# A change to a kernel

A Trainium2 kernel in Tile for eight cores. Each change is traced through the code before it is run; then its result is given, and at the end why.

## The inputs

From the reference program:

~~~python
D_MODEL = 2048
BATCH = 1
SEQ = 256
DEPTH = 2
SB_HEADS = 8
SB_HEAD_DIM = 128
SB_WIDTH = SB_HEADS * SB_HEAD_DIM
QUERY_BLOCK = 128
SSM_WIDTH = D_MODEL // 4
SSM_GROUP = 16
SSM_GROUPS = SSM_WIDTH // SSM_GROUP
SSM_STATE = 64
SCAN_CHUNK = 128
DT_MIN = 1e-3
DT_MAX = 1e-1
MEM_TOKENS = 256
MEM_HEADS = 4
MEM_HEAD_DIM = 128
MEM_WIDTH = MEM_HEADS * MEM_HEAD_DIM
N_BRANCHES = 3
IN_WIDTH = 3 * SB_WIDTH + SSM_WIDTH + MEM_WIDTH + N_BRANCHES * D_MODEL
D_FF = ((8 * D_MODEL + 3 * 256 - 1) // (3 * 256)) * 256
DN_ALPHA = (2 * DEPTH) ** 0.25
DN_BETA = (8 * DEPTH) ** -0.25
LN_EPS = 1e-5
kernel_name = "hybrid_sb_s5_mem_deepnorm"
~~~

The reference program's inputs, by name, type and shape, before any split over the cores:

~~~text
x: bfloat16 [1, 256, 2048]
mem: bfloat16 [1, 256, 2048]
w_in: bfloat16 [2, 2048, 10240]
b_in: bfloat16 [2, 10240]
sb_w_out: bfloat16 [2, 1024, 2048]
ssm_lambda_re: bfloat16 [2, 32, 64]
ssm_lambda_im: bfloat16 [2, 32, 64]
ssm_log_dt: bfloat16 [2, 32]
ssm_b_re: bfloat16 [2, 32, 64, 16]
ssm_b_im: bfloat16 [2, 32, 64, 16]
ssm_c_re: bfloat16 [2, 32, 16, 64]
ssm_c_im: bfloat16 [2, 32, 16, 64]
ssm_d: bfloat16 [2, 512]
ssm_w_glu: bfloat16 [2, 512, 1024]
ssm_w_out: bfloat16 [2, 512, 2048]
mem_w_kv: bfloat16 [2, 2048, 1024]
mem_w_out: bfloat16 [2, 512, 2048]
w_o: bfloat16 [2, 2048, 2048]
ln1_g: bfloat16 [2, 2048]
ln1_b: bfloat16 [2, 2048]
ffn_w_gate_up: bfloat16 [2, 2048, 11264]
ffn_w_down: bfloat16 [2, 5632, 2048]
ln2_g: bfloat16 [2, 2048]
ln2_b: bfloat16 [2, 2048]
~~~

## The kernel

This version passes the check below. Parts that the changes do not touch are left out, as marked.

~~~python
from contextlib import ExitStack
import concourse.bass as bass
import concourse.tile as tile
from concourse import mybir
BF = mybir.dt.bfloat16
F32 = mybir.dt.float32
I32 = mybir.dt.int32
AL = mybir.AluOpType
AF = mybir.ActivationFunctionType
X = mybir.AxisListType.X
ALL = ("core_a", "core_b", "hbm")
GROUPS = [list(range(8))]
D = 2048
ALPHA = 4.0 ** 0.25
EPS = 1e-5
FF = 5632
FFC = 704
TWO_PI = 6.2831845
INV_2PI = 0.15915494309189535
MAGIC = 12582912.0
SCALE = 128.0 ** -0.5
def input_shard_spec():
# ... lines 23 to 39 left out
def kernel(tc, ins, outs):
    nc = tc.nc
    V, S, PE, G, SP = nc.vector, nc.scalar, nc.tensor, nc.gpsimd, nc.sync
# ... lines 43 to 54 left out
    ):
        ctx = ExitStack()
        EN = mybir.EngineType
        ctx.enter_context(tc.manual_schedule(engines={EN.PE, EN.DVE, EN.Activation}))
        bulk = []
        DEPTH = 3
        def load1(dst, src):
            i = SP.dma_start(out=dst, in_=src)
            if len(bulk) >= DEPTH:
                tc.add_manual_dep(
                    i.ins, bulk[-DEPTH].ins.name,
                    mybir.DependencyInfo(mybir.DependencyClass.Sync, mybir.DependencyReason.DATA),
                    reason="few loads in flight",
                )
            bulk.append(i)
        def load(dst, src, step=None):
            n = dst.shape[1]
            step = step or n
            for k in range(0, n, step):
                load1(dst[:, k:k + step], src[:, k:k + step])
        RING = 32
        opened = []
        def exchange(dst, src, stream, **pattern):
            exchanges([(dst, src)], stream, **pattern)
        def exchanges(pairs, stream, **pattern):
            with tc.collective(replica_groups=GROUPS, shared_outs=[d for d, _ in pairs],
                               sems=2 * len(pairs) if opened else RING, stream=stream) as cc:
                opened.append(cc)
                incs = [cc.remote_dma_broadcast_einops(d, s, remote_sem=cc.sems[2 * i], local_sem=cc.sems[2 * i + 1], **pattern)
                        for i, (d, s) in enumerate(pairs)]
                for i, (d, s) in enumerate(pairs):
                    cc.wait_inc(cc.sems[2 * i + 1], nc.gpsimd.remote_dma_broadcast_local_sem_inc, acquire_for_writing=[s])
                    cc.wait_inc(cc.sems[2 * i], incs[i], acquire=[d])
        def acc(name="acc"):
            return pacc.tile([128, 512], F32, name=name, tag="acc")
        boot = wp.tile([128, 3, 4096], BF, name="boot", tag="wdn")
        memT = boot[:, 0, :].rearrange("p (r k t) -> p r k t", r=8, k=16)
        own = ap.tile([64, D], BF, name="own", tag="hbuf")
        for h in range(2):
            load1(own[h * 16:h * 16 + 16, :], ins["x"][0, bass.ds(pid * 16 + 128 * h, 16), :])
        load1(own[32:64, :], ins["mem"][0])
        ident = cp.tile([128, 128], BF, name="ident")
        G.memset(ident[:], 1.0)
        G.affine_select(out=ident[:], in_=ident[:], pattern=[[-1, 128]], compare_op=AL.is_equal,
                        fill=0.0, base=0, channel_multiplier=1)
        mth = cp.tile([128, 128], F32, name="mth")
        G.memset(mth[:], 1.0)
        G.affine_select(out=mth[:], in_=mth[:], pattern=[[-1, 128]], compare_op=AL.is_gt,
                        fill=-1.0, base=0, channel_multiplier=1)
        jvi = cp.tile([128, 42], I32, name="jvi")
        G.iota(jvi[:, 0:9], pattern=[[1, 9]], base=0, channel_multiplier=0)
        G.iota(jvi[:, 9:42], pattern=[[1, 33]], base=-1, channel_multiplier=0)
        jv = cp.tile([128, 42], F32, name="jv")
        same = cp.tile([128, 16, 8], F32, name="same")
        G.memset(same[:], 1.0 / D)
        G.affine_select(out=same[:], in_=same[:], pattern=[[-8, 16], [0, 8]], compare_op=AL.is_ge,
                        fill=0.0, base=0, channel_multiplier=1)
        G.affine_select(out=same[:], in_=same[:], pattern=[[8, 16], [0, 8]], compare_op=AL.is_ge,
                        fill=0.0, base=7, channel_multiplier=-1)
        erow = cp.tile([1, 129], F32, name="erow")
        G.memset(erow[:, 0:128], 1.0)
        G.memset(erow[:, 128:129], 4.0 * EPS)
        nhalf = cp.tile([128, 1], F32, name="nhalf")
        V.memset(nhalf[:], -0.5)
        ones = cp.tile([128, 1], F32, name="ones")
        V.memset(ones[:], 1.0)
        warm = cp.tile([128, 1], F32, name="warm")
        S.activation(warm[:], ones[:], AF.Exp)
        W = [dict(), dict()]
        def win(l):
            return ins["w_in"][l].rearrange("(k p) e -> p k e", p=128)
        def load_u(l):
            t = W[l]["u"] = wp.tile([128, 16, 64], BF, name="wu", tag="wu")
            load(t[:], win(l)[:, :, bass.ds(pid * 64 + 3072, 64)])
        def load_qkv(l, which):
            if "qkv" not in W[l]:
                W[l]["qkv"] = wp.tile([128, 3, 16, 128], BF, name="wqkv", tag="wqkv")
            for t in which:
                load(W[l]["qkv"][:, t], win(l)[:, :, bass.ds(pid * 128 + 1024 * t, 128)], 8)
        def load_kv(l):
            t = W[l]["kv"] = wp.tile([128, 16, 128], BF, name="wkv", tag="wkv")
            load(t[:], ins["mem_w_kv"][l].rearrange("(p k) e -> p k e", k=16))
        def load_qm(l):
            t = W[l]["qm"] = wp.tile([128, 16, 128], BF, name="wqm", tag="wqm")
            load(t[:], win(l)[:, :, bass.ds(head * 128 + 3584, 128)], 8)
        def load_gate(l, b):
            t = W[l][f"g{b}"] = wp.tile([128, 16, 256], BF, name=f"wg{b}", tag=f"wg{b}")
            load(t[:], win(l)[:, :, bass.ds(pid * 256 + 4096 + 2048 * b, 256)], 4)
        def load_small(l):
            w = W[l]
            blk = ap.tile([128, 40, 256], BF, name="wsmall", tag="hbuf")
            w["glu"] = blk[0:64, 0:8, :]
            glu = ins["ssm_w_glu"][l].rearrange("(r p) e -> p r e", p=64)
            load(blk[0:64, 0:8, 0:128], glu[:, :, bass.ds(head * 128, 128)])
            load(blk[0:64, 0:8, 128:256], glu[:, :, bass.ds(head * 128 + 512, 128)])
            w["sb"] = blk[:, 8:16, :]
            load(w["sb"], ins["sb_w_out"][l].rearrange("(k p) e -> p k e", p=128), 4)
            w["mem"] = blk[:, 20:24, :]
            load(w["mem"], ins["mem_w_out"][l].rearrange("(k p) e -> p k e", p=128))
            w["ssm"] = blk[:, 16:20, :]
            load(w["ssm"], ins["ssm_w_out"][l].rearrange("(k p) e -> p k e", p=128))
            w["o"] = blk[:, 24:40, :].rearrange("p (j n) e -> p j (n e)", j=2)
            for j in range(2):
                for n in range(0, D, 1024):
                    load1(w["o"][:, j, n:n + 1024], ins["w_o"][l][j * 128:j * 128 + 128, n:n + 1024])
        def load_gu(l, blocks, parts=(0, 1)):
            src = ins["ffn_w_gate_up"][l].rearrange("(k p) e -> p k e", p=128)
            for b in blocks:
                if b < 2:
                    for i in parts:
                        n = ("gate", "up")[i]
                        t = W[l][f"{n}{b}"] = wp.tile([128, 16, 256], BF, name=f"w{n}{b}", tag=("wga", "wg")[b] + str(i))
                        load(t[:], src[:, :, bass.ds(pid * FFC + FF * i + 256 * b, 256)], 4)
                else:
                    t = W[l]["gu2"] = wp.tile([128, 16, 384], BF, name="wgu2", tag="wqkv")
                    for i in range(2):
                        load(t[:, :, 192 * i:192 * i + 192], src[:, :, bass.ds(pid * FFC + FF * i + 512, 192)], 4)
        def load_down(l):
            t = W[l]["down"] = wp.tile([128, 6, D], BF, name="wdown", tag="wdn")
            src = ins["ffn_w_down"][l]
            for i in range(5):
                for n in range(0, D, 1024):
                    load1(t[:, i, n:n + 1024], src[i * 128:i * 128 + 128, n:n + 1024])
            load1(t[0:64, 5, :], src[640:704, :])
        P = [dict(), dict()]
        srow = cp.tile([4, 2 * 128 + 2], BF, name="srow")
        brow = boot[0:4, 1, :].rearrange("p (i c) -> p i c", i=2)
        cn = cp.tile([64, 2, 2, 2, 64], BF, name="cn")
        prow = boot[32:34, 1, 0:1536].rearrange("l (r p) -> l r p", r=12)
        col = cp.tile([128, 24], F32, name="col")
        lnp = cp.tile([128, 4, 2, 256], BF, name="lnp")
        LN = ("ln1_g", "ln2_g", "ln1_b", "ln2_b")
        def load_ssm_params():
            for i, n in enumerate(("ssm_lambda_re", "ssm_lambda_im")):
                S.dma_start(out=srow[:, i * 128:i * 128 + 128], in_=ins[n].rearrange("l (q g) p -> (l q) (g p)", q=2))
            S.dma_start(out=srow[:, 256:258], in_=ins["ssm_log_dt"].rearrange("l (q g) -> (l q) g", q=2))
            for i, n in enumerate(("ssm_b_re", "ssm_b_im")):
                S.dma_start(out=brow[:, i], in_=ins[n].rearrange("l (q g) p c -> (l q) (g p c)", q=2))
            for i, n in enumerate(("ssm_c_re", "ssm_c_im")):
                S.dma_start(out=cn[:, i, :, 0, :], in_=ins[n].rearrange("l g c p -> (g c) l p"))
        def load_params():
            b_in = ins["b_in"]
            SP.dma_start(out=prow[:, 0, 0:64], in_=b_in[:, bass.ds(pid * 64 + 3072, 64)])
            SP.dma_start(out=prow[:, 1:4, :], in_=b_in[:, 0:3072].rearrange("l (t p) -> l t p", t=3)[:, :, bass.ds(pid * 128, 128)])
            SP.dma_start(out=prow[:, 5:11, :].rearrange("l (b j) p -> l b (j p)", b=3),
                        in_=b_in[:, 4096:10240].rearrange("l (b p) -> l b p", b=3)[:, :, bass.ds(pid * 256, 256)])
            SP.dma_start(out=prow[:, 4, :], in_=b_in[:, bass.ds(head * 128 + 3584, 128)])
            SP.dma_start(out=prow[:, 11, 0:64], in_=ins["ssm_d"][:, :])
        def load_ln():
            for i, n in enumerate(LN):
                for l in range(2):
                    src = ins[n][l].rearrange("(c f) -> c f", c=8).unsqueeze(0).to_broadcast([16, 8, 256])
                    G.dma_start(out=lnp[:, i, l, :], in_=src)
                    P[l][n] = lnp[:, i, l]
        def load_xr():
            for h in range(2):
                xa[h] = ap.tile([128, 256], BF, name="xr", tag=f"xa{h}")
                src = ins["x"][0, bass.ds(pid * 16 + 128 * h, 16), :].rearrange("t (c f) -> (t c) f", c=8)
                G.dma_start(out=xa[h][:], in_=src)
        def prep_params():
            t = ptr.tile([128, 1024], BF, name="prt", tag="tr")
            for r in range(12):
                n = 64 if r in (0, 11) else 128
                PE.transpose(t[0:n, 2 * r:2 * r + 2], prow[:, r, 0:n], ident[32:34, 32:34])
            S.copy(col[0:64, :], t[0:64, 0:24])
            S.copy(col[64:128, 2:22], t[64:128, 2:22])
            G.tensor_scalar(col[:, 10:22], col[:, 10:22], 0.5, None, AL.mult)
            c = lambda r, l, n=128: col[0:n, 2 * r + l:2 * r + l + 1]
            for l in range(2):
                P[l].update(b_u=c(0, l, 64), b_q=c(1, l), b_k=c(2, l), b_v=c(3, l), b_qm=c(4, l), d=c(11, l, 64),
                            b_g=[[c(5 + 2 * b + j, l) for j in range(2)] for b in range(3)])
        pw = cp.tile([128, 3, 4, 9], F32, name="pw")
        cs = cp.tile([128, 2, 4, 42], F32, name="cs")
        sinS = cp.tile([128, 2, 4, 33], F32, name="sinS")
        bb = cp.tile([128, 2, 4, 16], F32, name="bb")
        mg = cp.tile([128, 4, 9], F32, name="mg")
        shared = {"pf": "mt2", "turns": "mt0", "tag": "me0", "tbg": "me1", "tav": "apt0", "tbv": "apt1",
                  "bd": "mt1"}
        f = lambda nm, shape, dt=F32: tp.tile(shape, dt, name=f"sp_{nm}", tag=shared.get(nm, f"sp_{nm}"), bufs=1)
        tables = {}
        def table_tiles(l, E):
            sw = tp.tile([128, 2, 2, 8, 64], BF, name="sw", tag="part", bufs=1)
            bd = f("bd", [128, 2, 2, 2, 64], BF)
            ck = cp.tile([128, 2, 2, 9, 64], BF, name="ck", tag="s_ck")
            decay = cp.tile([128, 2, 2, 17], F32, name="decay", tag="s_decay")
            tables[l] = sw, bd, ck, decay
            for t in (sw, ck, bd, decay):
                E.memset(t[:], 0.0)
        def prep_scalars():
            drow = f("drow", [4, 2, 64], BF)
            V.tensor_copy(drow[:], srow[:, 256:258].unsqueeze(2).to_broadcast([4, 2, 64]))
            t = ptr.tile([128, 1024], BF, name="srt", tag="tr")
# ... lines 247 to 265 left out
            def wrap(x):
                n = tp.tile([128, 4, 42], F32, name="sp_wr", tag="ath0", bufs=1)
                n = n[:, :, 0:x.shape[2]]
                V.tensor_scalar(n, x, MAGIC, None, AL.add)
                V.tensor_scalar(n, n, MAGIC, None, AL.subtract)
                V.tensor_sub(x, x, n)
# ... lines 272 to 314 left out
        def prep_tables(l):
            p = P[l]
            L = slice(2 * l, 2 * l + 2)
# ... lines 318 to 321 left out
            p["decay"] = decay
            def cplx(E, nm, dst, n, xr, xi, ar_, ai_, op):
                ta, tb = f("ta" + nm, [128, 2, 9, 16]), f("tb" + nm, [128, 2, 9, 16])
                E.tensor_tensor(ta[:, :, 0:n], xr, ar_, AL.mult)
                E.tensor_tensor(tb[:, :, 0:n], xi, ai_, AL.mult)
                for g in range(2):
                    for q in range(2):
                        c0 = (2 * q + g) * 16
                        E.tensor_tensor(dst[g * 64:g * 64 + 64, q, :, c0:c0 + 16],
                                        ta[g * 64:g * 64 + 64, q, 0:n], tb[g * 64:g * 64 + 64, q, 0:n], op)
            pk = lambda i, n: pw[:, i, L, 0:n].unsqueeze(3).to_broadcast([128, 2, n, 16])
            ex = lambda a, n: a.unsqueeze(2).to_broadcast([128, 2, n, 16])
            br_, bi_ = ex(bb[:, 0, L], 8), ex(bb[:, 1, L], 8)
            cplx(G, "g", sw[:, :, 0], 8, br_, bi_, pk(0, 8), pk(1, 8), AL.subtract)
            cplx(G, "g", sw[:, :, 1], 8, br_, bi_, pk(1, 8), pk(0, 8), AL.add)
            if l == 0:
                V.tensor_copy(cn[:, :, :, 1, :], cn[:, :, :, 0, :])
            cc_ = f("cc", [128, 2, 2, 16])
            for r in range(2):
                ct = ptr.tile([128, 1024], BF, name="ct", tag="tr")
# ... lines 342 to 346 left out
            cr_, ci_ = ex(cc_[:, 0], 9), ex(cc_[:, 1], 9)
            cplx(V, "v", ck[:, :, 0], 9, cr_, ci_, pk(0, 9), pk(1, 9), AL.subtract)
            yield
            cplx(V, "v", ck[:, :, 1], 9, cr_, ci_, pk(2, 9), pk(0, 9), AL.subtract)
# ... lines 351 to 357 left out
            wt = cp.tile([128, 16, 128], BF, name="wt", tag="s_wt")
            for hh in range(2):
                tps = ptr.tile([128, 1024], BF, name="wtp", tag="tr")
# ... lines 361 to 374 left out
            kp = cp.tile([128, 4, 64], BF, name="kp", tag="s_kp")
# ... lines 376 to 378 left out
            p["kp"] = kp
        def XT(xT, k):
            return xT[:, :, (k % 2) * 8 + k // 2, :]
        def gather_inputs():
            t = ptr.tile([128, 1024], BF, name="xt", tag="tr")
# ... lines 384 to 386 left out
            tm = ptr.tile([128, 1024], BF, name="mt", tag="tr")
            for k in range(16):
                PE.transpose(tm[:, k * 32:k * 32 + 32], own[32:64, k::16], ident[32:64, 32:64])
            xs = ap.tile([128, 2, 256], BF, name="xs", tag="kvs")
            for h, copy in enumerate((V.tensor_copy, S.copy)):
                copy(xs[:, h].rearrange("p (k t) -> p k t", k=16),
                     t[:, 0:512].rearrange("p (k h t) -> p h k t", k=16, h=2)[:, h])
            xT = boot[:, 2, :].rearrange("p (r f) -> p r f", r=8)
            ms = ap.tile([128, 512], BF, name="ms", tag="hm")
            S.copy(ms[:], tm[:, 0:512])
            exchanges([(xT, xs[:].rearrange("p h f -> p (h f)")), (memT.rearrange("p r k t -> p r (k t)"), ms[:])],
                      "x", repeat="R p f -> S p R f")
            return [xT.rearrange("p r (h k t) -> p h r k t", h=2, k=16)[:, h] for h in range(2)]
        xa = [None, None]
        class MemKV:
            def __init__(s, l):
                s.l = l
            def mm(s):
                ps = acc("kvps")
                for k in range(16):
                    PE.matmul(ps[:, 0:256], W[s.l]["kv"][:, k, :], memT[:, :, k, :], start=k == 0, stop=k == 15)
                mine = ap.tile([128, 256], BF, name="kvm", tag="lxo")
                S.copy(mine[:], ps[:, 0:256])
                s.every = ap.tile([128, 8, 256], BF, name="kva", tag=("recv", "xT0")[s.l], bufs=s.l + 1)
                exchange(s.every[:], mine[:], "kv", repeat="R p f -> S p R f")
            def sel(s):
                l = s.l
                sel = ap.tile([128, 2, 256], BF, name="kvs", tag="kvs")
                V.tensor_copy(sel[:, 0:1, :], s.every[:, bass.ds(head, 1), :])
                V.tensor_copy(sel[:, 1:2, :], s.every[:, bass.ds(head + 4, 1), :])
                km = cp.tile([128, 256], BF, name=f"km{l}")
                G.tensor_copy(km[:], sel[:, 0, :])
                vm = cp.tile([128, 2, 128], BF, name=f"vm{l}")
                t = ptr.tile([128, 1024], BF, name="vmt", tag="tr")
                for b in range(2):
                    PE.transpose(t[:, b * 128:(b + 1) * 128], sel[:, 1, b * 128:(b + 1) * 128], ident[:])
                S.copy(vm[:].rearrange("p a b -> p (a b)"), t[:, 0:256])
                P[l]["km"], P[l]["vm"] = km, vm
        class Layer:
            def __init__(s, l):
                s.l, s.w, s.p = l, W[l], P[l]
                s.kT = ap.tile([128, 256], BF, name="kT", tag="kT")
                s.vn = ap.tile([128, 2, 128], BF, name="vn", tag="vn")
                s.last = None
        class Mix:
            def __init__(s, L, h, xT):
                s.L, s.l, s.h, s.xT, s.p, s.w = L, L.l, h, xT, L.p, L.w
                s.out = ap.tile([128, 256], BF, name="mixo", tag=f"mixo{h}")
                s.gt = ap.tile([128, 3, 2, 128], BF, name="gt", tag=f"gt{h}")
            def t(s, nm, shape, dt=F32):
                return tp.tile(shape, dt, name=nm, tag=nm, bufs=1)
            def th(s, nm, shape, dt=F32):
                return tp.tile(shape, dt, name=nm, tag=f"{nm}{s.h}", bufs=1)
            def u(s):
                s.u2 = u2 = tp.tile([128, 128], BF, name="u2", tag=f"u2{s.h}", bufs=1)
                ups = acc("ups")
                for k in range(16):
                    PE.matmul(ups[0:64, 0:128], s.w["u"][:, k, :], XT(s.xT, k), start=k == 0, stop=k == 15)
                S.activation(u2[0:64, :], ups[0:64, 0:128], AF.Identity, bias=s.p["b_u"])
                S.activation(u2[64:128, 1:128], ups[0:64, 0:127], AF.Identity, bias=s.p["b_u"])
                V.memset(u2[64:128, 0:128:8], 0.0)
            def sps(s):
                u2, p, h = s.u2, s.p, s.h
                sps = acc("sps")
                for q in range(2):
                    for r in range(2):
                        for kk in range(4):
                            c0 = (r * 2 + q) * 16
                            PE.matmul(sps[:, c0:c0 + 16], p["wt"][:, (q * 2 + r) * 4 + kk, :], u2[:, 7 - 2 * kk::8],
                                      start=kk == 0, stop=kk == 3)
                rot = lambda a, i: a[:, :, 16 * h + i:16 * h + i + 16]
                cosb = lambda i: rot(p["cos"], i).unsqueeze(1).to_broadcast([128, 2, 2, 16])
                sin = lambda r, i: rot(p["sinS"][:, r], i)
                m1, m2 = s.t("ss_m1", [128, 2, 2, 17]), s.t("ss_m2", [128, 2, 2, 16])
                sx = s.t("ss_sx", [128, 2, 2, 16])
                gt = tp.tile([128, 2, 2, 17], F32, name="ss_g", tag="ss_g", bufs=2)
                S.copy(sx[:].rearrange("n r q j -> n (r q j)"), sps[:, 0:64])
                if h == 0:
                    V.memset(m1[:, :, :, 0:1], 0.0)
                else:
                    V.tensor_copy(m1[:, :, :, 0:1], s.L.last[:, :, :, 16:17])
                V.tensor_tensor(m1[:, :, :, 1:17], sx[:], cosb(1), AL.mult)
                for r in range(2):
                    V.tensor_mul(m2[:, r], sx[:, 1 - r], sin(r, 1))
                V.tensor_add(m1[:, :, :, 1:17], m1[:, :, :, 1:17], m2[:])
                fl = lambda t: t[:].rearrange("n r q j -> n (r q j)")
                V.tensor_tensor_scan(fl(gt), fl(p["decay"]), fl(m1), 0.0, AL.mult, AL.add)
                s.L.last = gt
                V.tensor_tensor(sx[:], gt[:, :, :, 0:16], cosb(0), AL.mult)
                for r in range(2):
                    V.tensor_mul(m2[:, r], gt[:, 1 - r, :, 0:16], sin(r, 0))
                s.hp = s.th("ss_hp", [128, 2, 2, 16], BF)
                V.tensor_sub(s.hp[:], sx[:], m2[:])
            def yps(s):
                u2, p, hp = s.u2, s.p, s.hp
                yps = acc("yps")
                yv = yps[0:64, 0:128].rearrange("n (j t) -> n j t", t=8)
                uv = u2[:].rearrange("n (j t) -> n j t", t=8)
                for kk in range(4):
                    k = 2 * kk
                    PE.matmul(yv[:, :, k:8], p["kp"][:, kk, :], uv[:, :, 0:8 - k], start=kk == 0, stop=False)
                for t in range(8):
                    for q in range(2):
                        for r in range(2):
                            PE.matmul(yv[:, :, t], p["ck"][:, q, r, t + 1, :], hp[:, r, q, :], start=False,
                                      stop=t == 7 and q == 1 and r == 1)
                y, th = (s.th(f"gl_{n}", [64, 128]) for n in ("y", "th"))
                y2 = s.t("gl_y2", [64, 128])
                V.scalar_tensor_tensor(y[:], u2[0:64, :], p["d"], yps[0:64, 0:128], AL.mult, AL.add)
                V.tensor_mul(y2[:], y[:], y[:])
                V.tensor_scalar(y2[:], y2[:], 0.044715, 1.0, AL.mult, AL.add)
                V.tensor_mul(y2[:], y2[:], y[:])
                S.activation(th[:], y2[:], AF.Tanh, scale=0.7978845608028654)
                s.y, s.gth = y, th
            def gelu(s):
                y, th = s.y, s.gth
                gm = ap.tile([64, 128], BF, name="gm", tag=f"gm{s.h}")
                V.scalar_tensor_tensor(gm[:], th[:], 1.0, y[:], AL.add, AL.mult)
                s.ga = ap.tile([64, 8, 128], BF, name="ga", tag=f"ga{s.h}")
                exchange(s.ga[:], gm[:], f"g{s.h}", repeat="R p f -> S p R f")
            def glu(s):
                w = s.w["glu"]
                gs = s.t("gs", [64, 8, 64], BF)
                V.tensor_copy(gs[:], s.ga[:, :, bass.ds(half * 64, 64)])
                pa, pb = acc("gpa"), acc("gpb")
                for dst, c0 in ((pb, 128), (pa, 0)):
                    for r in range(8):
                        PE.matmul(dst[:, 0:64], w[:, r, c0:c0 + 128], gs[:, r, :], start=r == 0, stop=r == 7)
                th = s.t("gth", [128, 64])
                S.activation(th[:], pb[:, 0:64], AF.Tanh, scale=0.25)
                V.scalar_tensor_tensor(s.out[:, 192:256], th[:], 1.0, pa[:, 0:64], AL.add, AL.mult)
            def send(s):
                s.all = ap.tile([128, 8, 256], BF, name="sg", tag=f"sg{s.h}")
                exchange(s.all[:], s.out[:], f"s{s.h}", repeat="R p f -> S p R f")
            def proj(s, t):
                ps = acc("qk")
                for k in range(16):
                    PE.matmul(ps[:, 0:128], s.w["qkv"][:, t, k, :], XT(s.xT, k), start=k == 0, stop=k == 15)
                return ps[:, 0:128]
            def k(s):
                S.activation(s.L.kT[:, s.h * 128:(s.h + 1) * 128], s.proj(1), AF.Identity, bias=s.p["b_k"])
            def q(s):
                s.qT = s.th("qT", [128, 128], BF)
                S.activation(s.qT[:], s.proj(0), AF.Identity, bias=s.p["b_q"])
            def v(s):
                s.vT = s.th("vT", [128, 128], BF)
                S.activation(s.vT[:], s.proj(2), AF.Identity, bias=s.p["b_v"])
            def vt(s):
                t = ptr.tile([128, 1024], BF, name="vt", tag="tr")
                PE.transpose(t[:, 0:128], s.vT[:], ident[:])
                S.copy(s.L.vn[:, s.h, :], t[:, 0:128])
            def zmm(s):
                n = 128 * (s.h + 1)
                zp = acc("zp")
                PE.matmul(zp[:, 0:n], s.qT[:], s.L.kT[:, 0:n], start=True, stop=True)
                s.a = a = s.th("ath", [128, 256])
                S.activation(a[:, 0:n], zp[:, 0:n], AF.Tanh, scale=0.5 * SCALE)
            def zd(s):
                n = 128 * (s.h + 1)
                a, pt = s.a, s.th("apt", [128, 258])
                V.tensor_tensor(a[:, n - 128:n], a[:, n - 128:n], mth[:], AL.min)
                V.tensor_scalar(a[:, 0:n], a[:, 0:n], -0.5, 0.5, AL.mult, AL.add)
                V.memset(pt[:, n:n + 1], 1.0)
                V.tensor_tensor_scan(pt[:, 0:n][:, ::-1], a[:, 0:n][:, ::-1], ones[:].to_broadcast([128, n]), 1.0,
                                     AL.mult, AL.mult)
                s.wb = tp.tile([128, 256], BF, name="awb", tag=f"awb{s.h}", bufs=1)
                V.tensor_sub(s.wb[:, 0:n], pt[:, 1:n + 1], pt[:, 0:n])
            def awt(s):
                n = 128 * (s.h + 1)
                t = ptr.tile([128, 1024], BF, name="awt", tag="tr")
                for b in range(s.h + 1):
                    PE.transpose(t[:, b * 128:(b + 1) * 128], s.wb[:, b * 128:(b + 1) * 128], ident[:])
                s.wT = tp.tile([128, 256], BF, name="awT", tag=f"awT{s.h}", bufs=1)
                S.copy(s.wT[:, 0:n], t[:, 0:n])
            def sbp(s):
                ps = acc("sbp")
                for b in range(s.h + 1):
                    PE.matmul(ps[:, 0:128], s.L.vn[:, b, :], s.wT[:, b * 128:(b + 1) * 128], start=b == 0, stop=b == s.h)
                V.tensor_copy(s.out[:, 0:128], ps[:, 0:128])
            def xs(s):
                s.xsel = s.t("xs", [128, 4, 16, 16], BF)
                V.tensor_copy(s.xsel[:], s.xT[:, bass.ds(half * 4, 4), :, :])
            def qm(s):
                ps = acc("qmp")
                for k in range(16):
                    PE.matmul(ps[:, 0:64], s.w["qm"][:, k, :], XT(s.xsel, k), start=k == 0, stop=k == 15)
                s.qmT = s.th("qm", [128, 64], BF)
                S.activation(s.qmT[:], ps[:, 0:64], AF.Identity, bias=s.p["b_qm"])
            def smp(s):
                sp = acc("smp")
                PE.matmul(sp[0:64, 0:256], s.qmT[:], s.p["km"][:], start=True, stop=True)
                s.mx = mx = tp.tile([64, 4], F32, name="mx", tag="mx")
                V.reduce_max(mx[:, 0:1], sp[0:64, 0:256], axis=X)
                V.tensor_scalar(mx[:, 1:2], mx[:, 0:1], -SCALE, None, AL.mult)
                s.e = e = s.th("me", [64, 256])
                S.activation(e[:], sp[0:64, 0:256], AF.Exp, bias=mx[:, 1:2], scale=SCALE, accum_out=mx[:, 2:3])
            def soft(s):
                mx, e = s.mx, s.e
                V.reciprocal(mx[:, 3:4], mx[:, 2:3])
                s.pb = s.th("mpb", [64, 256], BF)
                V.tensor_scalar(s.pb[:], e[:], mx[:, 3:4], None, AL.mult)
            def mpt(s):
                t = ptr.tile([128, 1024], BF, name="mpt", tag="tr")
                for b in range(2):
                    PE.transpose(t[:, b * 64:(b + 1) * 64], s.pb[:, b * 128:(b + 1) * 128], ident[0:64, 0:64])
                s.pT = s.th("mpT", [128, 2, 64], BF)
                S.copy(s.pT[:].rearrange("p b t -> p (b t)"), t[:, 0:128])
            def mmp(s):
                ps = acc("mmp")
                for b in range(2):
                    PE.matmul(ps[:, 0:64], s.p["vm"][:, b, :], s.pT[:, b, :], start=b == 0, stop=b == 1)
                V.tensor_copy(s.out[:, 128:192], ps[:, 0:64])
            def g(s, b, js=(0, 1)):
                for j in js:
                    ps = acc("gps")
                    for k in range(16):
                        PE.matmul(ps[:, 0:128], s.w[f"g{b}"][:, k, j * 128:(j + 1) * 128], XT(s.xT, k),
                                  start=k == 0, stop=k == 15)
                    S.activation(s.gt[:, b, j, :], ps[:, 0:128], AF.Tanh, scale=0.5, bias=s.p["b_g"][b][j])
            def br(s, j):
                w, all_ = s.w, s.all
                if j == 0:
                    s.mm = ap.tile([128, 2, 128], BF, name="mrg", tag=f"mrg{s.h}")
                    s.bp = [None, None]
                ps = s.bp[j] = [acc(f"br{b}") for b in range(3)]
                for b, wt, kn, rhs in (
                    (0, w["sb"], 8, lambda k: all_[:, k, 0:128]),
                    (2, w["mem"], 4, lambda k: all_[:, k::4, 128:192]),
                    (1, w["ssm"], 4, lambda k: all_[:, k::4, 192:256]),
                ):
                    for k in range(kn):
                        PE.matmul(ps[b][:, 0:128], wt[:, k, j * 128:(j + 1) * 128], rhs(k),
                                  start=k == 0, stop=k == kn - 1)
            def gated(s, j):
                ps, m = s.bp[j], [s.t(f"mt{b}", [128, 2, 128]) for b in range(3)] if j == 0 else s.bm
                s.bm = m
                for b in (0, 2, 1):
                    V.scalar_tensor_tensor(m[b][:, j], s.gt[:, b, j], 1.0, ps[b][:, 0:128], AL.add, AL.mult)
                V.tensor_add(m[0][:, j], m[0][:, j], m[2][:, j])
                V.scalar_tensor_tensor(s.mm[:, j], m[1][:, j], 0.25, m[0][:, j], AL.mult, AL.add)
            def wo(s):
                return Norm(s.L, 1, s.h).sums(
                    [lambda n, j=j: (s.mm[:, j, :], s.w["o"][:, j, n]) for j in range(2)], ((0, 1, 2), (3,)))
        class Norm:
            def __init__(s, L, which, h):
                s.L, s.l, s.n, s.h, s.p = L, L.l, which, h, L.p
                s.xo = None
            def sums(s, terms, runs):
                part = tp.tile([128, D], BF, name="part", tag="part", bufs=1)
                for run in runs:
                    ps = {n: acc("pp") for n in run}
                    for i, term in enumerate(terms):
                        for n in run:
                            a, b = term(slice(n * 512, n * 512 + 512))
                            PE.matmul(ps[n][:], a, b, start=i == 0, stop=i == len(terms) - 1)
                    for n in run:
                        (S.copy, V.tensor_copy)[n % 2](part[:, n * 512:n * 512 + 512], ps[n][:])
                s.recv = ap.tile([128, 8, 256], BF, name="recv", tag="recv")
                exchange(s.recv[:], part[:], f"p{s.h}", rearrange="R (S t) (c f) -> S (t c) R f", sizes={"c": 8})
                return s
            def reduce(s):
                h = s.h
                y = s.y = tp.tile([128, 256], F32, name="ly", tag=f"ly{h}", bufs=1)
                z = s.z = tp.tile([128, 256], F32, name="lz", tag=f"lz{h}", bufs=1)
                st = s.st = tp.tile([128, 2], F32, name="lst", tag=f"lst{h}", bufs=1)
                total = acc("tot")
                for r in range(8):
                    PE.matmul(total[:, 0:256], ident[:], s.recv[:, r, :], start=r == 0, stop=r == 7)
                V.scalar_tensor_tensor(y[:], xa[h][:], 2.0 * ALPHA, total[:, 0:256], AL.mult, AL.add, accum_out=st[:, 0:1])
                S.activation(z[:], y[:], AF.Square, accum_out=st[:, 1:2])
            def stats(s):
                h, st = s.h, s.st
                ps = acc("lps")
                PE.matmul(ps[:, 0:2], same[:].rearrange("p t c -> p (t c)"), st[:], start=True, stop=False)
                PE.matmul(ps[:, 1:2], erow[:, 0:128], erow[:, 128:129], start=False, stop=True)
                m = s.m = tp.tile([128, 4], F32, name="lm", tag=f"lm{h}", bufs=1)
                V.tensor_scalar(m[:, 0:1], ps[:, 0:1], -1.0, None, AL.mult)
                V.scalar_tensor_tensor(m[:, 1:2], m[:, 0:1], ps[:, 0:1], ps[:, 1:2], AL.mult, AL.add)
                G.tensor_tensor(m[:, 3:4], m[:, 1:2], nhalf[:], AL.pow)
            def apply(s):
                m, h, z = s.m, s.h, s.z
                if s.xo is not None:
                    return s.xo
                V.tensor_scalar(z[:], s.y[:], m[:, 0:1], m[:, 3:4], AL.add, AL.mult)
                V.tensor_mul(z[:], z[:], s.p[f"ln{s.n}_g"])
                xo = ap.tile([128, 256], BF, name="lxo", tag="lxo")
                V.tensor_add(xo[:], z[:], s.p[f"ln{s.n}_b"])
                s.xo = xo
                return xo
            def spread(s):
                xo, h = s.apply(), s.h
                t = ptr.tile([128, 1024], BF, name="lt", tag="tr")
                for j in range(2):
                    PE.transpose(t[:, j * 128:(j + 1) * 128], xo[:, j * 128:(j + 1) * 128], ident[:])
                xs = ap.tile([128, 256], BF, name="lxs", tag="lxs")
                V.tensor_copy(xs[:].rearrange("p (j c t) -> p j c t", j=2, c=8),
                              t[:, 0:256].rearrange("p (j t c) -> p j c t", j=2, t=16))
                xT = ap.tile([128, 8, 16, 16], BF, name=f"xT{h}", tag=f"xT{h}", bufs=2)
                exchange(xT[:].rearrange("p r k t -> p r (k t)"), xs[:], f"x{h}", repeat="R p f -> S p R f")
                na = ap.tile([128, 256], F32, name="xa", tag=f"xa{h}", bufs=1)
                G.tensor_tensor(na[:], s.z[:], s.p[f"ln{s.n}_b"], AL.add)
                xa[h] = na
                return xT
            def final(s):
                xo, h = s.apply(), s.h
                xf = ap.tile([128, D], BF, name=f"xf{h}", tag=f"xT{h}", bufs=2)
                exchange(xf[:], xo[:], f"x{h}", repeat="R (t c) f -> S (R t) (c f)", sizes={"c": 8})
                for n, q in enumerate((SP, S)):
                    q.dma_start(out=out[h * 128 + n * 64:h * 128 + n * 64 + 64, :], in_=xf[n * 64:n * 64 + 64, :])
        class Ffn:
            def __init__(s, L, h, xT):
                s.L, s.l, s.w, s.h, s.xT = L, L.l, L.w, h, xT
                s.hm = ap.tile([128, 6, 128], BF, name="hm", tag="hm")
            def mm(s, ps, c, w, col):
                for k in range(16):
                    PE.matmul(ps[:, c:c + 128], w[:, k, col:col + 128], XT(s.xT, k), start=k == 0, stop=k == 15)
            def silu(s, pg):
                p, n = pg.shape
                t = tp.tile([128, 256], F32, name="fth", tag="fth")
                th = t[0:p, 0:n]
                S.activation(th, pg, AF.Tanh, scale=0.5)
                V.scalar_tensor_tensor(th, th, 1.0, pg, AL.add, AL.mult)
                return th
            def gate(s, b):
                pg = acc("fg")
                for i in range(2):
                    s.mm(pg, i * 128, s.w[f"gate{b}"], i * 128)
                s.th = s.silu(pg[:, 0:256])
            def up(s, b):
                pu = acc("fu")
                for i in range(2):
                    s.mm(pu, i * 128, s.w[f"up{b}"], i * 128)
                V.tensor_mul(s.hm[:, 2 * b:2 * b + 2, :].rearrange("p a b -> p (a b)"), s.th, pu[:, 0:256])
                s.order = getattr(s, "order", []) + [2 * b, 2 * b + 1]
            def tail(s):
                w = s.w["gu2"]
                px, pyz = acc("fx"), acc("fyz")
                s.mm(px, 0, w, 0)
                s.mm(pyz, 0, w, 128)
                tx = s.silu(px[:, 0:128])
                s.mm(pyz, 128, w, 256)
                u4 = tp.tile([128, 128], F32, name="fu4", tag="fu4", bufs=1)
                u5 = tp.tile([64, 128], F32, name="fu5", tag="fu5", bufs=1)
                S.copy(u4[0:64, :], pyz[64:128, 0:128])
                S.copy(u4[64:128, :], pyz[0:64, 128:256])
                V.tensor_mul(s.hm[:, 4, :], tx, u4[:])
                S.copy(u5[:], pyz[64:128, 128:256])
                V.tensor_mul(s.hm[0:64, 5, :], s.silu(pyz[0:64, 0:128]), u5[:])
                s.order = getattr(s, "order", []) + [4, 5]
            def down(s):
                rows = lambda i: 128 if i < 5 else 64
                return Norm(s.L, 2, s.h).sums(
                    [lambda c, i=i, n=rows(i): (s.hm[0:n, i, :], s.w["down"][0:n, i, c]) for i in s.order], ((0, 1), (2, 3)))
        load_ssm_params()
        table_tiles(0, V)
        V.tensor_copy(jv[:], jvi[:])
        load_u(0)
        load_params()
        load_kv(0)
        load_qkv(0, (1, 0))
        load_gate(0, 0)
        load_qkv(0, (2,))
        load_qm(0)
        load_gate(0, 1)
        load_gate(0, 2)
        xT = gather_inputs()
# ... lines 753 to 756 left out
        for _ in sc:
            pass
        load_small(0)
        L = Layer(0)
        a, b = [Mix(L, h, xT[h]) for h in range(2)]
        a.u()
        b.u()
        pt = prep_tables(0)
        next(pt)
        next(pt)
        next(pt)
        kv = MemKV(0)
        kv.mm()
        load_xr()
        load_ln()
        load_kv(1)
        load_gu(0, (0, 2))
        a.k()
        b.k()
        a.q()
        b.q()
        for _ in pt:
            pass
        a.zmm()
        b.zmm()
        a.sps()
        a.v()
        b.sps()
        b.v()
        a.g(0, (0,))
        a.xs()
        a.yps()
        a.vt()
        a.qm()
        b.xs()
        b.vt()
        a.gelu()
        b.qm()
        b.yps()
        a.zd()
        kv.sel()
        a.g(0, (1,))
        b.gelu()
        a.awt()
        a.smp()
        b.zd()
        b.smp()
        a.sbp()
        a.soft()
        b.awt()
        b.soft()
        a.mpt()
        b.sbp()
        a.g(1, (0,))
        b.mpt()
        a.mmp()
        b.mmp()
        a.glu()
        a.send()
        a.g(1, (1,))
        b.glu()
        b.send()
        a.g(2)
        b.g(0, (0,))
        load_gu(0, (1,), (0,))
        load_down(0)
        load_gu(0, (1,), (1,))
        load_u(1)
        load_qm(1)
        a.br(0)
        a.br(1)
        a.gated(0)
        a.gated(1)
        n0 = a.wo()
        b.g(0, (1,))
        b.g(1)
        kv = MemKV(1)
        kv.mm()
        n0.reduce()
        b.g(2, (0,))
        n0.stats()
        b.g(2, (1,))
        load_gate(1, 2)
        b.br(0)
        n0.apply()
        b.br(1)
        b.gated(0)
        x0 = n0.spread()
        b.gated(1)
        n1 = b.wo()
        for l in range(2):
            if l == 0:
                load_small(1)
            A = Ffn(L, 0, x0)
            A.gate(0)
            A.up(0)
            A.tail()
            if l == 0:
                kv.sel()
            n1.reduce()
            A.gate(1)
            n1.stats()
            n1.apply()
            A.up(1)
            x1 = n1.spread()
            n0 = A.down()
            B = Ffn(L, 1, x1)
            if l == 0:
                table_tiles(1, G)
                pt = prep_tables(1)
                next(pt)
            B.tail()
            if l == 0:
                load_qkv(1, (1, 0, 2))
                next(pt)
            B.gate(1)
            if l == 0:
                next(pt)
            n0.reduce()
            B.up(1)
            n0.stats()
            if l == 0:
                load_gate(1, 0)
                load_gate(1, 1)
            n0.apply()
            B.gate(0)
            if l == 0:
                for _ in pt:
                    pass
            if l == 0:
                xT0 = n0.spread()
                load_gu(1, (0,))
            else:
                n0.final()
            B.up(0)
            n1 = B.down()
            if l == 1:
                n1.reduce()
                n1.stats()
                n1.final()
                break
            load_down(1)
            L = Layer(1)
            a = Mix(L, 0, xT0)
            a.xs()
            a.u()
            a.k()
# ... lines 904 to 973 left out
~~~

## The check

Each version is built for the chip and then run in the instruction-level simulator with its race detector on. The run must end, and the outputs must be finite and agree with the reference within bounds. A version can fail by a data race, a semaphore race, a deadlock, NaN or inf, wrong values, a read of memory that it has not written, or a refusal by the build. The simulator fills memory that was never written with NaN and refuses most reads of bytes that still belong to an earlier tile. Tile gives a tile its slot at its first write; tiles of one tag take their slots in the order in which the code first writes them, while other ready work may be reordered; a deadlock over slots is found when the kernel is built.

## Change 1, to the kernel above

~~~diff
--- before.py
+++ after.py
@@ -87,8 +87,8 @@
                     cc.wait_inc(cc.sems[2 * i], incs[i], acquire=[d])
         def acc(name="acc"):
             return pacc.tile([128, 512], F32, name=name, tag="acc")
-        boot = wp.tile([128, 3, 4096], BF, name="boot", tag="wdn")
-        memT = boot[:, 0, :].rearrange("p (r k t) -> p r k t", r=8, k=16)
+        boot = wp.tile([128, 2, 4096], BF, name="boot", tag="wdn")
+        memT = wp.tile([128, 8, 16, 32], BF, name="memT", tag="wdm")
         own = ap.tile([64, D], BF, name="own", tag="hbuf")
         for h in range(2):
             load1(own[h * 16:h * 16 + 16, :], ins["x"][0, bass.ds(pid * 16 + 128 * h, 16), :])
@@ -170,12 +170,13 @@
                     for i in range(2):
                         load(t[:, :, 192 * i:192 * i + 192], src[:, :, bass.ds(pid * FFC + FF * i + 512, 192)], 4)
         def load_down(l):
-            t = W[l]["down"] = wp.tile([128, 6, D], BF, name="wdown", tag="wdn")
+            first = wp.tile([128, 4, D], BF, name="wdown", tag="wdn")
+            last = wp.tile([128, 2, D], BF, name="wdownb", tag="wdm")
+            t = W[l]["down"] = [(first, i, 128) for i in range(4)] + [(last, 0, 128), (last, 1, 64)]
             src = ins["ffn_w_down"][l]
-            for i in range(5):
-                for n in range(0, D, 1024):
-                    load1(t[:, i, n:n + 1024], src[i * 128:i * 128 + 128, n:n + 1024])
-            load1(t[0:64, 5, :], src[640:704, :])
+            for i, (w, j, n) in enumerate(t):
+                for c in range(0, D, 1024):
+                    load1(w[0:n, j, c:c + 1024], src[i * 128:i * 128 + n, c:c + 1024])
         P = [dict(), dict()]
         srow = cp.tile([4, 2 * 128 + 2], BF, name="srow")
         brow = boot[0:4, 1, :].rearrange("p (i c) -> p i c", i=2)
@@ -332,8 +333,8 @@
             pk = lambda i, n: pw[:, i, L, 0:n].unsqueeze(3).to_broadcast([128, 2, n, 16])
             ex = lambda a, n: a.unsqueeze(2).to_broadcast([128, 2, n, 16])
             br_, bi_ = ex(bb[:, 0, L], 8), ex(bb[:, 1, L], 8)
-            cplx(G, "g", sw[:, :, 0], 8, br_, bi_, pk(0, 8), pk(1, 8), AL.subtract)
-            cplx(G, "g", sw[:, :, 1], 8, br_, bi_, pk(1, 8), pk(0, 8), AL.add)
+            cplx((G, V)[l], "gv"[l], sw[:, :, 0], 8, br_, bi_, pk(0, 8), pk(1, 8), AL.subtract)
+            cplx((G, V)[l], "gv"[l], sw[:, :, 1], 8, br_, bi_, pk(1, 8), pk(0, 8), AL.add)
             if l == 0:
                 V.tensor_copy(cn[:, :, :, 1, :], cn[:, :, :, 0, :])
             cc_ = f("cc", [128, 2, 2, 16])
@@ -391,10 +392,10 @@
             for h, copy in enumerate((V.tensor_copy, S.copy)):
                 copy(xs[:, h].rearrange("p (k t) -> p k t", k=16),
                      t[:, 0:512].rearrange("p (k h t) -> p h k t", k=16, h=2)[:, h])
-            xT = boot[:, 2, :].rearrange("p (r f) -> p r f", r=8)
-            ms = ap.tile([128, 512], BF, name="ms", tag="hm")
+            xT = boot[:, 0, :].rearrange("p (r f) -> p r f", r=8)
+            ms = ap.tile([128, 512], BF, name="ms", tag="hm0")
             S.copy(ms[:], tm[:, 0:512])
-            exchanges([(xT, xs[:].rearrange("p h f -> p (h f)")), (memT.rearrange("p r k t -> p r (k t)"), ms[:])],
+            exchanges([(xT, xs[:].rearrange("p h f -> p (h f)")), (memT[:].rearrange("p r k t -> p r (k t)"), ms[:])],
                       "x", repeat="R p f -> S p R f")
             return [xT.rearrange("p r (h k t) -> p h r k t", h=2, k=16)[:, h] for h in range(2)]
         xa = [None, None]
@@ -414,9 +415,9 @@
                 sel = ap.tile([128, 2, 256], BF, name="kvs", tag="kvs")
                 V.tensor_copy(sel[:, 0:1, :], s.every[:, bass.ds(head, 1), :])
                 V.tensor_copy(sel[:, 1:2, :], s.every[:, bass.ds(head + 4, 1), :])
-                km = cp.tile([128, 256], BF, name=f"km{l}")
+                km = cp.tile([128, 256], BF, name=f"km{l}", tag="km")
                 G.tensor_copy(km[:], sel[:, 0, :])
-                vm = cp.tile([128, 2, 128], BF, name=f"vm{l}")
+                vm = cp.tile([128, 2, 128], BF, name=f"vm{l}", tag="vm")
                 t = ptr.tile([128, 1024], BF, name="vmt", tag="tr")
                 for b in range(2):
                     PE.transpose(t[:, b * 128:(b + 1) * 128], sel[:, 1, b * 128:(b + 1) * 128], ident[:])
@@ -631,7 +632,7 @@
             def __init__(s, L, which, h):
                 s.L, s.l, s.n, s.h, s.p = L, L.l, which, h, L.p
                 s.xo = None
-            def sums(s, terms, runs):
+            def sums(s, terms, runs, between=()):
                 part = tp.tile([128, D], BF, name="part", tag="part", bufs=1)
                 for run in runs:
                     ps = {n: acc("pp") for n in run}
@@ -641,6 +642,8 @@
                             PE.matmul(ps[n][:], a, b, start=i == 0, stop=i == len(terms) - 1)
                     for n in run:
                         (S.copy, V.tensor_copy)[n % 2](part[:, n * 512:n * 512 + 512], ps[n][:])
+                    for stage in between if run is runs[0] else ():
+                        stage()
                 s.recv = ap.tile([128, 8, 256], BF, name="recv", tag="recv")
                 exchange(s.recv[:], part[:], f"p{s.h}", rearrange="R (S t) (c f) -> S (t c) R f", sizes={"c": 8})
                 return s
@@ -696,7 +699,7 @@
         class Ffn:
             def __init__(s, L, h, xT):
                 s.L, s.l, s.w, s.h, s.xT = L, L.l, L.w, h, xT
-                s.hm = ap.tile([128, 6, 128], BF, name="hm", tag="hm")
+                s.hm = ap.tile([128, 6, 128], BF, name="hm", tag=f"hm{h}")
             def mm(s, ps, c, w, col):
                 for k in range(16):
                     PE.matmul(ps[:, c:c + 128], w[:, k, col:col + 128], XT(s.xT, k), start=k == 0, stop=k == 15)
@@ -725,18 +728,19 @@
                 s.mm(pyz, 0, w, 128)
                 tx = s.silu(px[:, 0:128])
                 s.mm(pyz, 128, w, 256)
-                u4 = tp.tile([128, 128], F32, name="fu4", tag="fu4", bufs=1)
-                u5 = tp.tile([64, 128], F32, name="fu5", tag="fu5", bufs=1)
+                u4 = tp.tile([128, 128], F32, name="fu4", tag="mt0", bufs=1)
+                u5 = tp.tile([64, 128], F32, name="fu5", tag="ath1", bufs=1)
                 S.copy(u4[0:64, :], pyz[64:128, 0:128])
                 S.copy(u4[64:128, :], pyz[0:64, 128:256])
                 V.tensor_mul(s.hm[:, 4, :], tx, u4[:])
                 S.copy(u5[:], pyz[64:128, 128:256])
                 V.tensor_mul(s.hm[0:64, 5, :], s.silu(pyz[0:64, 0:128]), u5[:])
                 s.order = getattr(s, "order", []) + [4, 5]
-            def down(s):
-                rows = lambda i: 128 if i < 5 else 64
-                return Norm(s.L, 2, s.h).sums(
-                    [lambda c, i=i, n=rows(i): (s.hm[0:n, i, :], s.w["down"][0:n, i, c]) for i in s.order], ((0, 1), (2, 3)))
+            def down(s, between=()):
+                def term(i):
+                    w, j, n = s.w["down"][i]
+                    return lambda c: (s.hm[0:n, i, :], w[0:n, j, c])
+                return Norm(s.L, 2, s.h).sums([term(i) for i in s.order], ((0, 1), (2, 3)), between)
         load_ssm_params()
         table_tiles(0, V)
         V.tensor_copy(jv[:], jvi[:])
@@ -767,9 +771,6 @@
         next(pt)
         kv = MemKV(0)
         kv.mm()
-        load_xr()
-        load_ln()
-        load_kv(1)
         load_gu(0, (0, 2))
         a.k()
         b.k()
@@ -780,117 +781,128 @@
         a.zmm()
         b.zmm()
         a.sps()
+        a.g(0, (0,))
+        b.sps()
+        a.g(0, (1,))
+        a.xs()
+        b.g(0)
+        a.yps()
         a.v()
-        b.sps()
+        a.zd()
+        b.yps()
         b.v()
-        a.g(0, (0,))
-        a.xs()
-        a.yps()
+        a.gelu()
+        b.zd()
+        b.gelu()
+        load_xr()
+        load_ln()
         a.vt()
         a.qm()
         b.xs()
         b.vt()
-        a.gelu()
         b.qm()
-        b.yps()
-        a.zd()
         kv.sel()
-        a.g(0, (1,))
-        b.gelu()
         a.awt()
         a.smp()
-        b.zd()
+        b.awt()
         b.smp()
+        a.g(1, (0,))
         a.sbp()
+        b.sbp()
         a.soft()
-        b.awt()
         b.soft()
+        a.g(1, (1,))
         a.mpt()
-        b.sbp()
-        a.g(1, (0,))
         b.mpt()
+        b.g(1, (0,))
         a.mmp()
         b.mmp()
         a.glu()
         a.send()
-        a.g(1, (1,))
+        b.g(1, (1,))
         b.glu()
         b.send()
-        a.g(2)
-        b.g(0, (0,))
-        load_gu(0, (1,), (0,))
+        load_gu(0, (1,))
+        load_kv(1)
         load_down(0)
-        load_gu(0, (1,), (1,))
         load_u(1)
         load_qm(1)
+        a.g(2)
+        b.g(2, (0,))
+        load_gate(1, 2)
         a.br(0)
         a.br(1)
         a.gated(0)
         a.gated(1)
+        b.g(2, (1,))
         n0 = a.wo()
-        b.g(0, (1,))
-        b.g(1)
-        kv = MemKV(1)
-        kv.mm()
-        n0.reduce()
-        b.g(2, (0,))
-        n0.stats()
-        b.g(2, (1,))
-        load_gate(1, 2)
         b.br(0)
-        n0.apply()
         b.br(1)
         b.gated(0)
-        x0 = n0.spread()
         b.gated(1)
         n1 = b.wo()
+        load_small(1)
+        n0.reduce()
+        n0.stats()
+        n0.apply()
+        x0 = n0.spread()
+        table_tiles(1, V)
+        n1.reduce()
+        n1.stats()
+        n1.apply()
+        x1 = n1.spread()
+        pt = prep_tables(1)
         for l in range(2):
+            A, B = Ffn(L, 0, x0), None
+            A.gate(0)
             if l == 0:
-                load_small(1)
-            A = Ffn(L, 0, x0)
-            A.gate(0)
+                next(pt)
             A.up(0)
             A.tail()
             if l == 0:
-                kv.sel()
-            n1.reduce()
+                next(pt)
+            else:
+                n1.reduce()
             A.gate(1)
-            n1.stats()
-            n1.apply()
+            if l == 0:
+                next(pt)
+            else:
+                n1.stats()
+                n1.apply()
             A.up(1)
-            x1 = n1.spread()
-            n0 = A.down()
+            if l == 0:
+                kv = MemKV(1)
+                kv.mm()
+            else:
+                x1 = n1.spread()
             B = Ffn(L, 1, x1)
             if l == 0:
-                table_tiles(1, G)
-                pt = prep_tables(1)
-                next(pt)
+                B.gate(0)
+                B.up(0)
+                for _ in pt:
+                    pass
+            n0 = A.down()
+            if l == 1:
+                B.gate(0)
+                B.up(0)
             B.tail()
             if l == 0:
                 load_qkv(1, (1, 0, 2))
-                next(pt)
             B.gate(1)
+            n0.reduce()
             if l == 0:
-                next(pt)
-            n0.reduce()
+                load_gate(1, 0)
             B.up(1)
             n0.stats()
+            n0.apply()
             if l == 0:
-                load_gate(1, 0)
                 load_gate(1, 1)
-            n0.apply()
-            B.gate(0)
-            if l == 0:
-                for _ in pt:
-                    pass
-            if l == 0:
-                xT0 = n0.spread()
                 load_gu(1, (0,))
+                out0 = []
+                n1 = B.down([kv.sel, lambda: out0.append(n0.spread())])
+                xT0 = out0[0]
             else:
-                n0.final()
-            B.up(0)
-            n1 = B.down()
-            if l == 1:
+                n1 = B.down([n0.final])
                 n1.reduce()
                 n1.stats()
                 n1.final()
~~~

### Trace

1. The hunks, in order.
   - `boot` shrinks to [128, 2, 4096] on tag `wdn`. `memT` becomes its own tile on `wdm`.
   - `load_down` splits into `first` (`wdn`) and `last` (`wdm`) and keeps a list of triples in `W[l]["down"]`.
   - `cplx` for layer 1 runs on V with suffix "v" (tags `apt0`, `apt1`).
   - `xT` moves to `boot[:, 0, :]`, and `ms` to tag `hm0`.
   - `km` and `vm` share tags between the layers.
   - `sums` gains `between`.
   - `hm` becomes `hm0`/`hm1`; `fu4` goes to `mt0` and `fu5` to `ath1`.
   - `down` reads the triples.
   - The main schedule is reordered: `MemKV(1).mm`, `kv.sel`, `table_tiles(1, V)`, the pieces of `prep_tables(1)`, both layer-0 norms, and the loads.

2. Views of `boot`. `brow = boot[0:4, 1, :]` and `prow = boot[32:34, 1, 0:1536]` stay on index 1. `xT` takes index 0, where `memT` was. Index 2 has no remaining printed user. `memT` is [128, 8, 16, 32], so `memT[:, :, k, :]` gives 8 × 32 = 256 columns, matching `ps[:, 0:256]`. The bytes are written by the second pair of `exchanges` before any read.

3. Bytes. `boot` was 3 × 4096 × 2 = 24576. It is now 16384 on `wdn` plus 8192 on `wdm`. `first` is 4 × 2048 × 2 = 16384 and `last` is 8192, so both fit exactly. The pool depths are in left-out lines. At one buffer, the second `hm` adds 1536, while `fu4`, `fu5`, one `km` and one `vm` drop 512 each. The net is a decrease of 512.

4. `load_down` indices. At i=0, `first[0:128, 0]` takes rows 0–127. At i=3, `first[..., 3]` takes 384–511. At i=4, `last[..., 0]` takes 512–639. At i=5, `last[0:64, 1]` takes 640–703. Each is cut at c = 0 and 1024. `term(i)` pairs `hm[0:n, i]` with `w[0:n, j, c]`, with 64 rows on both sides at i=5. All twelve chunks are written under the names that are read.

5. Does `load_down(0)` deadlock on `memT`? The first write of `last` is traced before `MemKV(1).mm()`, which still reads `memT`. The load must therefore wait for a matmul later in the code. SP is not in the manual set, but `load1` chains every load to the third one before it, so all loads after `load_down(0)` wait as well. Before `kv.mm()`, PE runs `A.gate(0)`, `A.up(0)`, `A.tail`, `A.gate(1)` and `A.up(1)`. Their weights come from `load_gu(0, (0, 2))` and `load_gu(0, (1,))`, both traced ahead of `load_down(0)`. `load_kv(1)` is also ahead. The loads behind (`load_u(1)`, `load_qm(1)`, `load_gate(1, 2)`, `load_small(1)`) feed layer 1 only. `n0 = A.down()` follows `kv.mm()`. There is no cycle.

6. Other weight slots. `load_gu(0, (1,))` takes `wg0` and `wg1`, last read by `b.g(0)` and `b.g(1, (1,))`, both earlier. Block 2 takes `wqkv` after `b.v()`, which needs no later load. `first` waits for `b.g(2, (1,))`, the last `xT` reader, whose own weights come from `load_gate(0, 2)`. `load_gate(1, 2)` waits for that same matmul. `load_gate(1, 0)` follows `B.gate(1)`, `load_gate(1, 1)` follows `B.up(1)`, and `load_gu(1, (0,))` follows `B.up(0)`. Each old reader precedes, or can run without, the new load.

7. Tag `part`, one buffer: `sw` (8192 bytes per partition) shares it with the norm partials. `table_tiles(1, V)` comes after `b.wo()`, so its memset waits only for that exchange's source to be released. `for _ in pt` ends before `A.down()` writes its `part`. Had the first piece of `pt`, in which V writes `sw`, been left for after `A.down`, V would have blocked, but the l == 0 branch drains `pt` first.

8. Count of yields: layer 0 calls `next(pt)` three times and then drains. Layer 1 now does the same inside `A`: after gate(0), after tail, after gate(1). Part of `prep_tables` is left out, but it is the same generator, so StopIteration cannot appear at layer 1 alone.

9. `cplx` on V: inputs `ta[g*64:...]` and `tb[g*64:...]` start on the same partition, 0 or 64, so the quadrant hazard of the Trainium skill's VectorE page does not arise. Tiles `tav`/`tbv` reuse `apt0`/`apt1`, whose layer-0 readers end in `zd`. The memsets of `sw` are on V too, ahead in order.

10. Tag `xT0`, two buffers: `x0` is now first, `every` of `kv` second, and `xT0` third. The third needs one of the two released. `x0` ends at `A.up(1)`, and `kv.sel` comes before the spread in `[kv.sel, lambda: ...]`. Both slots are therefore free in time.

11. `recv`, if one buffer: `n1 = b.wo()` now precedes `n0.reduce()`. The second exchange waits for the PE reads of the first, while PE itself moves past the `b.wo` matmuls into `n0.reduce`. Nothing in `n0.reduce` waits on the second exchange. The `lxo` order is n0, n1, then `mine`; each earlier `xo` is transposed before the next write.

12. `between` parses as `(between if run is runs[0] else ())`, so it runs once, after run (0, 1). By then both `pp` tiles have their copies traced, and `kv.sel` and `spread` use only `ptr`. The lambda runs while `n0` is still A's norm. `out0[0]` is filled before it is read. At l == 1, `n0.final` uses the cached `xo`.

13. Is `s.order` complete? For A it is 0,1,4,5,2,3. For B, up(0), tail, up(1) give the same at both l, and the old trailing `B.up(0)` is removed. Since `B.up(0)` at l == 0 precedes `A.down`, a shared `hm` would have clashed; `hm0`/`hm1` separate them.

14. Short-lived tiles: `fu4` on `mt0` follows `b.gated(1)`, the last reader of `m[0]`. `fu5` on `ath1` follows `b.zd`. `bd` on `mt1` is first written after `b.gated(1)` as well. `km`/`vm` of layer 1 are written after `b.smp` and `b.mmp` of layer 0.

15. Mix reorder: `a.xs` is read by `a.qm` before `b.xs`. `b.sps` follows `a.sps`, so `s.L.last` is set. `gl_y2` is read by the Tanh of `a.yps` before `b.yps`. `kv.sel` precedes `a.smp`. `load_xr` and `load_ln` still precede `n0.reduce`. `b.br(0)`, `b.br(1)` open six `acc` tiles, as `a.br` does before `a.gated`.

16. Weighing: no step ends in a fault. The riskiest new access is the write of `last` over `memT` with its reader traced much later. It is closed by `load_gu(0, (1,))` and `load_kv(1)` standing before `load_down(0)`, and by `kv.mm()` standing before `A.down()`. Semaphore reuse by the reordered exchanges rests on the builder and remains the residual risk. The forecast is a pass.

Verdict before the run: it passes the check (chance of passing: 80 in 100).

### Result

The version passed the check.

## Why change 1 passed

A near version deadlocked:

~~~text
concourse.bass_interp.DeadlockException: Deadlock detected!
Tile recv_1374 (needed by I-1376, InstRemoteDMABroadcastHostgenTriggerAnt from kernel.py::80) is waiting for a slot of tag 'recv' (without tag= or offset=, a tile's tag is its name) of pool 'act' (bufs=1); all of that tag's slots are held by kva_506.
Tile xs_747 (needed by I-748, InstTensorCopy from kernel.py::569) is waiting for a slot of tag 'xs' (without tag= or offset=, a tile's tag is its name) of pool 'tmp' (bufs=1); all of that tag's slots are held by xs_745.
[cut]
~~~

From that version to this one:

~~~diff
--- before.py
+++ after.py
@@ -730,5 +730,5 @@
                 s.mm(pyz, 128, w, 256)
                 u4 = tp.tile([128, 128], F32, name="fu4", tag="mt0", bufs=1)
-                u5 = tp.tile([64, 128], F32, name="fu5", tag="mt1", bufs=1)
+                u5 = tp.tile([64, 128], F32, name="fu5", tag="ath1", bufs=1)
                 S.copy(u4[0:64, :], pyz[64:128, 0:128])
                 S.copy(u4[64:128, :], pyz[0:64, 128:256])
@@ -786,5 +786,4 @@
         a.g(0, (1,))
         a.xs()
-        b.xs()
         b.g(0)
         a.yps()
@@ -800,4 +799,5 @@
         a.vt()
         a.qm()
+        b.xs()
         b.vt()
         b.qm()
~~~

The place that the near version broke is the single `xs` slot: `s.xsel = s.t("xs", ...)` has `bufs=1`. `b.xs()` can write only once `a.qm()` on PE has read A's tile. `tc.manual_schedule(engines={EN.PE, EN.DVE, EN.Activation})` keeps these three engines in code order.

In this version V runs A's and B's `yps` and `zd` before `b.xs()`, which stands after `a.qm()`. So V waits for a matmul that needs nothing behind it on V.

In the near version `b.xs()` stood straight after `a.xs()`. Its copy held V ahead of the V work of `a.yps()`. The Tanh of `a.yps()` on ScalarE then lacked `y2`, and `a.v()`'s activation stood behind it. PE's `a.vt()` lacked `vT`, and `a.qm()`, the only release, stood behind `a.vt()`.

The message names the pair: `xs_747` (InstTensorCopy) waits on the slot held by `xs_745`. The `recv` entry likely follows from it: `kva_506` is freed by `kv.sel()`, whose copies queue on the blocked V. The deciding rule, from code and message: a one-buffer tile's next write must not precede, on an in-order engine, work that the old tile's last reader needs. The kernel before the change also had `a.qm()` before `b.xs()`. The diff also moves `fu5` from `mt1`, the tag of `bd`, to `ath1`; the printed part of the message names no `mt1` slot, so nothing shown tells whether that tag would have blocked as well.

On a chip. No chip run of this version is shown, and a pass in the simulator leaves that open.

The trace in hindsight. The forecast was right. Step 15 touched the deciding line ("`a.xs` is read by `a.qm` before `b.xs`") but did not follow the V, ScalarE and PE queues, so it never showed that `a.qm` can run before `b.xs`. Step 16 named `last` over `memT` as the riskiest place instead.

Step 7 is false: "`sw` (8192 bytes per partition)". The shape [128, 2, 2, 8, 64] in bf16 is 2 × 2 × 8 × 64 × 2 = 4096 bytes, the same as a norm's `part`.

Step 3 rests on buffer counts in left-out lines, and step 8 on a partly left-out generator; the one-buffer condition of step 11 is what the near version's message prints for `recv` (`bufs=1`). The pass settles the doubts about space and slots, and those about semaphores for the simulator only.

To carry over. When stages of two halves are reordered under a manual schedule and share a one-buffer tag, follow the second half's write through each in-order engine to the first half's last reader, and check that nothing that reader needs is queued behind the write.
